# A change to a kernel

A Trainium2 kernel in Tile. Each change is traced through the code before it is run; then its result is given, and at the end why.

## The inputs

From the reference program:

~~~python
D_MODEL = 1024
BATCH = 1
SEQ = 512
DEPTH = 2
HEAD_DIM = 64
A_HEADS = 4
DILATED_PATTERNS = ((128, 1), (512, 4), (2048, 16))
WIN_BLOCK = 64
B_HEADS = 8
MLA_Q_LORA = 384
MLA_KV_LORA = 256
MLA_NOPE = 64
MLA_ROPE = 32
MLA_V = 64
ROPE_THETA = 10000.0
C_HEADS = 4
DIFF_QK = 32
DIFF_V = 64
D_FF = 2816
QUERY_BLOCK = 128
EPS = 1e-6
NEG_INF = -1e30
A_COLS = 3 * A_HEADS * HEAD_DIM
B_COLS = MLA_Q_LORA + MLA_KV_LORA + MLA_ROPE
C_COLS = 2 * (C_HEADS * 2 * DIFF_QK) + C_HEADS * DIFF_V
N_IN = A_COLS + B_COLS + C_COLS
D_MIX = A_HEADS * HEAD_DIM + B_HEADS * MLA_V + C_HEADS * DIFF_V
kernel_name = "hybrid_dilated_mla_diff_macaron_encoder"
_drawn_inputs = setup_inputs
def setup_inputs(seed: int = 0) -> dict:
    key = jax.random.key(seed)
    ks = iter(jax.random.split(key, 32))
    f32 = jnp.float32
    def dense(shape, fan_in):
        return jax.random.normal(next(ks), shape, f32) * (fan_in ** -0.5)
    def gain(shape):
        return 1.0 + 0.02 * jax.random.normal(next(ks), shape, f32)
    return {
        "x": jax.random.normal(next(ks), (BATCH, SEQ, D_MODEL), f32),
        "positions": jnp.broadcast_to(jnp.arange(SEQ, dtype=jnp.int32), (BATCH, SEQ)),
        "ffn1_norm": gain((DEPTH, D_MODEL)),
        "ffn1_w_gate": dense((DEPTH, D_MODEL, D_FF), D_MODEL),
        "ffn1_w_up": dense((DEPTH, D_MODEL, D_FF), D_MODEL),
        "ffn1_w_down": dense((DEPTH, D_FF, D_MODEL), D_FF),
        "mix_norm": gain((DEPTH, D_MODEL)),
        "w_in": dense((DEPTH, D_MODEL, N_IN), D_MODEL),
        "mla_q_norm": gain((DEPTH, MLA_Q_LORA)),
        "mla_w_uq": dense((DEPTH, MLA_Q_LORA, B_HEADS * (MLA_NOPE + MLA_ROPE)), MLA_Q_LORA),
        "mla_kv_norm": gain((DEPTH, MLA_KV_LORA)),
        "mla_w_ukv": dense((DEPTH, MLA_KV_LORA, B_HEADS * (MLA_NOPE + MLA_V)), MLA_KV_LORA),
        "diff_lambda_q1": 0.1 * jax.random.normal(next(ks), (DEPTH, DIFF_QK), f32),
        "diff_lambda_k1": 0.1 * jax.random.normal(next(ks), (DEPTH, DIFF_QK), f32),
        "diff_lambda_q2": 0.1 * jax.random.normal(next(ks), (DEPTH, DIFF_QK), f32),
        "diff_lambda_k2": 0.1 * jax.random.normal(next(ks), (DEPTH, DIFF_QK), f32),
        "diff_head_norm": gain((DEPTH, DIFF_V)),
        "w_out": dense((DEPTH, D_MIX, D_MODEL), D_MIX),
        "ffn2_norm": gain((DEPTH, D_MODEL)),
        "ffn2_w_gate": dense((DEPTH, D_MODEL, D_FF), D_MODEL),
        "ffn2_w_up": dense((DEPTH, D_MODEL, D_FF), D_MODEL),
        "ffn2_w_down": dense((DEPTH, D_FF, D_MODEL), D_FF),
        "final_norm": gain((D_MODEL,)),
    }
def setup_inputs(seed=0):
    import zlib
    import numpy as np
    out = dict(_drawn_inputs(seed))
    spreads = {}
    factors = {'ffn1_norm': 4.17,
     'mix_norm': 2.944,
     'mla_q_norm': 8.0,
     'mla_kv_norm': 8.0,
     'diff_lambda_k2': 4.032,
     'diff_head_norm': 5.375,
     'ffn2_norm': 5.408,
     'final_norm': 2.741}
    for name, (base, spread) in spreads.items():
        noise = np.random.default_rng([zlib.crc32(name.encode()), seed]).standard_normal(out[name].shape)
        drawn = base * np.exp(spread * noise) if base else spread * noise
        out[name] = __import__('jax').numpy.asarray(drawn.astype(out[name].dtype))
    for name, factor in factors.items():
        out[name] = (out[name] * factor).astype(out[name].dtype)
    return out
~~~

## The kernel

This version passes the check below. Parts that the changes do not touch are left out, as marked.

~~~python
import heapq
import math
from contextlib import ExitStack
from functools import partial
import numpy as np
import concourse.bass as bass
import concourse.tile as tile
from concourse import mybir
F32 = mybir.dt.float32
F32R = mybir.dt.float32r
I32 = mybir.dt.int32
AF = mybir.ActivationFunctionType
ALU = mybir.AluOpType
AX = mybir.AxisListType
P = 128
D = 1024
S = 512
DEPTH = 2
DFF = 2816
# ... lines 20 to 26 stand in the diff
CUT = 288
A_SLOPE = [2.0 ** -(2 * i + 1) for i in range(4)]
C_SLOPE = [2.0 ** -(2 * i + 2) for i in range(4)]
BIG = 3.0e38
G_F1, G_MIX, G_F2, G_FIN, G_Q, G_KV, G_DH = 0, 16, 32, 48, 56, 62, 66
NG = 68
C_ID, C_BONES, C_ONES, C_INV, C_SGN, C_CSC, C_ASC = 0, 128, 256, 384, 385, 386, 388
NCONST = 390
class Base:
    def __init__(self, pool, shape, dtype, name, n):
        self.pool, self.shape, self.dtype, self.name, self.n = pool, list(shape), dtype, name, n
        self.log = []
        self.users = 0
        self.tile = self.place = None
class View:
    def __init__(self, base, box, shape, cuts, plain=True):
        self.base, self.box, self.shape, self.cuts, self.plain = base, box, shape, cuts, plain
    def __getitem__(self, idx):
        if not isinstance(idx, tuple):
            idx = (idx,)
        box, shape = list(self.box), []
        dim = 0
        for d, n in enumerate(self.shape):
            i = idx[d] if d < len(idx) else slice(None)
            if isinstance(i, int):
                lo, hi = i, i + 1
            else:
                lo, hi, _ = i.indices(n)
                shape.append(len(range(*i.indices(n))))
            if self.plain:
                a = self.dims[d] if hasattr(self, "dims") else d
                box[a] = (box[a][0] + lo, box[a][0] + hi)
        v = View(self.base, box, shape, self.cuts + [lambda t: t[idx]], self.plain)
        if self.plain:
            dims = self.dims if hasattr(self, "dims") else list(range(len(self.shape)))
            v.dims = [a for d, a in enumerate(dims) if not (d < len(idx) and isinstance(idx[d], int))]
            if any(isinstance(i, slice) and i.step not in (None, 1) for i in idx):
                v.plain = False
        return v
    def _same(self, cut, shape=None, plain=None):
        v = View(self.base, self.box, self.shape if shape is None else shape, self.cuts + [cut],
                 self.plain if plain is None else plain)
# ... lines 69 to 71 left out
    def bitcast(self, dt):
        return self._same(lambda t: t.bitcast(dt))
    def rearrange(self, pattern, shape, **kw):
        return self._same(lambda t: t.rearrange(pattern, **kw), shape, False)
    def broadcast_to(self, shape):
        return self._same(lambda t: t.broadcast_to(shape), shape, False)
    def real(self):
        t = self.base.tile
        for c in self.cuts:
            t = c(t)
        return t
    def free(self):
        n = 1
# ... lines 85 to 90 stand in the diff
def overlap(a, b):
    return all(x[0] < y[1] and y[0] < x[1] for x, y in zip(a, b))
class Engine:
    def __init__(self, rec, name, nc_eng):
        self.rec, self.name, self.nc_eng = rec, name, nc_eng
    def __getattr__(self, what):
        fn = getattr(self.nc_eng, what)
        def record(*args, after=(), **kw):
            return self.rec.add(self.name, what, fn, args, kw, after)
        return record
SETS = {AF.Silu: 1, AF.Exp: 2, AF.Ln: 2, AF.Sin: 3}
HOP = {("PE", "ACT"): 140, ("PE", "DVE"): 140, ("ACT", "DVE"): 70, ("DVE", "ACT"): 70, ("ACT", "PE"): 205, ("DVE", "PE"): 200,
       ("POOL", "PE"): 90, ("ACT", "POOL"): 155, ("DVE", "POOL"): 145, ("POOL", "ACT"): 15, ("POOL", "DVE"): 15}
class Recorder:
    def __init__(self, nc, pools, sizes, window):
        self.nc = nc
        self.pools, self.sizes, self.window = pools, sizes, window
        self.ops = []
        self.n = 0
        self.hold = {}
        self.tensor = Engine(self, "PE", nc.tensor)
        self.vector = Engine(self, "DVE", nc.vector)
        self.scalar = Engine(self, "ACT", nc.scalar)
        self.gpsimd = Engine(self, "POOL", nc.gpsimd)
        self.sync = Engine(self, "DMA", nc.sync)
    def tile(self, pool, shape, dtype, name):
        self.n += 1
        b = Base(pool, shape, dtype, f"{name}_{self.n}", self.n)
        return View(b, [(0, s) for s in shape], list(shape), [])
    def cost(self, eng, what, args, kw, out):
        n = out.free() if isinstance(out, View) else 1
        psum = any(isinstance(a, View) and a.base.pool == "psum" for a in args[1:])
# ... lines 123 to 126 left out
        if eng == "DVE":
            if what in ("tensor_copy", "tensor_scalar") and not psum:
# ... lines 129 to 131 left out
            return 65 + 1.05 * n + (64 if any(isinstance(a, View) and a.free() == 1 for a in args[1:]) else 0), 60
        if eng == "ACT":
            if what == "preload_act_table_set":
                return 1283, 0
            t = (55 if psum else 95) + 0.835 * n
# ... lines 137 to 145 stand in the diff
        o.prio, o.hold = o.idx, self.hold
        views = [a for a in list(args) + list(kw.values()) if isinstance(a, View)]
        out = args[0] if args and isinstance(args[0], View) else None
        o.writes = [v for v in (out, kw.get("accum_out")) if v is not None]
        if eng == "DMA" and out is None:
            out = next(iter(views))
        o.reads = [v for v in views if not any(v is w for w in o.writes)] + list(after)
        o.dur, o.lat = self.cost(eng, what, args, kw, out)
        o.func = 2 if what == "preload_act_table_set" else SETS.get(args[2], 0) if what == "activation" else 0
        deps = set()
        for v in o.reads:
            for i, box, w in v.base.log:
                if w and overlap(box, v.box):
                    deps.add(i)
        for v in o.writes:
            for i, box, w in v.base.log:
                if overlap(box, v.box):
                    deps.add(i)
# ... lines 164 to 166 left out
        for v in o.reads:
            v.base.log.append((o.idx, v.box, False))
        for v in o.writes:
            inside = lambda box: all(y[0] <= x[0] and x[1] <= y[1] for x, y in zip(box, v.box))
            v.base.log = [e for e in v.base.log if not inside(e[1])] if v.plain else v.base.log
            v.base.log.append((o.idx, v.box, True))
        o.deps = deps
        self.ops.append(o)
        return o
    def spans(self):
        first, last = {}, {}
# ... lines 178 to 181 left out
        load = {p: np.zeros(len(self.ops) + 1, np.int32) for p in self.sizes}
# ... lines 183 to 187 left out
    def schedule(self):
# ... lines 189 to 192 left out
        for o in ops:
            waits[o.idx] = len(o.deps)
            for i in o.deps:
                outs[i].append(o.idx)
        load, first, last = self.spans()
# ... lines 198 to 200 left out
        left = {}
# ... lines 202 to 205 left out
        done = [False] * len(ops)
        oldest = 0
        table = 0
        order = []
        for o in ops:
            if not waits[o.idx]:
# ... lines 212 to 214 left out
        while nleft:
            while releases and releases[0][0] <= t:
                _, k, pool, n = heapq.heappop(releases)
# ... lines 218 to 299 left out
        return order
    def issue(self):
        for o in self.schedule():
            for b in o.bases.values():
                if b.tile is None:
                    kw = {} if b.place is None else {"tag": f"{b.pool}{b.place}"}
                    b.tile = self.pools[b.pool].tile(b.shape, b.dtype, name=b.name, **kw)
            real = lambda a: a.real() if isinstance(a, View) else a
            o.fn(*[real(a) for a in o.args], **{k: real(a) for k, a in o.kw.items()})
def slowly(steps, n):
    for _ in steps:
        for _ in range(n):
            yield
def finish(steps):
    while True:
# ... lines 315 to 318 left out
class Kern:
    def __init__(self, ctx, tc, io, out):
        self.nc = tc
        self.io = io
        self.out = out
        self.n = 0
        self.nd, self.ba = [], [[] for _ in range(4)]
        self.running = []
    def name(self, s):
        self.n += 1
        return f"{s}_{self.n}"
    def slot(self, s, dt=F32, parts=P):
# ... lines 331 to 341 stand in the diff
        return self.nc.tile("psum", [P, S], F32, s)
    def col(self, s, n=1):
        return self.nc.tile("small", [P, n], F32, s)
    def start(self, steps):
        self.running.append(steps)
    def tick(self):
        for g in list(self.running):
            if next(g, 1):
                self.running.remove(g)
    def ticking(self, steps):
        for _ in steps:
            self.tick()
    def settle(self):
        while self.running:
# ... lines 356 to 367 stand in the diff
    def load_piece(self, n):
# ... lines 369 to 380 stand in the diff
            nc.gpsimd.dma_start(t[:, 1], b[0], accum_op=ALU.add)
        elif kind == "b":
            nc.sync.dma_start(t[:, 1], b[3])
        else:
            nc.sync.dma_start(t[:, 0], b[2])
            nc.gpsimd.dma_start(t[:, 0], b[3], accum_op=ALU.add)
            nc.sync.dma_start(t[:, 1], b[1])
        return t
    def split_piece(self, n):
        nc = self.nc
# ... lines 391 to 419 stand in the diff
        mm = partial(self.nc.tensor.matmul, **kw)
        mm(ps, a[0], b[0], start=first, stop=False)
        mm(ps, a[0], b[1], start=False, stop=False)
        mm(ps, a[1], b[0], start=False, stop=last)
    class Norm:
        pass
    def norm_chunk(self, nm, src, gain, last):
        nc = self.nc
        lo = None
        if gain is not None and nm.fold:
            self.start(self.norm_fold(nm, src, gain, nm.n))
            nm.n += 1
        elif gain is not None:
            lo = self.norm_split(nm, src, gain)
        sq = self.slot("sq")
        nc.scalar.activation(sq, src, AF.Square)
# ... lines 436 to 438 left out
        if nm.acc is None:
            nm.acc = sq
        else:
            nc.gpsimd.tensor_tensor(nm.acc, nm.acc, sq, ALU.add)
# ... lines 443 to 447 left out
    def norm_split(self, nm, src, gain):
        nc = self.nc
        hi, lo = self.pair("xg")
        nc.scalar.activation(hi, src, AF.Copy, scale=gain)
        nm.xg.append((hi, lo))
        return lambda: nc.vector.scalar_tensor_tensor(lo, src, gain, hi.bitcast(F32), ALU.mult, ALU.subtract)
    def norm_fold(self, nm, src, gain, m):
        nc = self.nc
        left, right = slice(0, HS), slice(HS, S)
        g = self.slot("xg")
        nm.xg[m] = g
        nc.scalar.activation(g, src, AF.Copy, scale=gain)
# ... lines 460 to 481 left out
        t, fac, g1 = nm.t[m], nm.fac[m], nm.xg[m]
# ... lines 483 to 493 left out
        nc.scalar.copy(h, t34)
        if not nm.plain:
            nc.vector.tensor_tensor(vl, g, vh.bitcast(F32), ALU.subtract)
        yield
        nc.vector.tensor_tensor(l2, t[:, right], h2.bitcast(F32), ALU.subtract)
        nc.vector.tensor_tensor(l, t34, h.bitcast(F32), ALU.subtract)
        fac["21"], fac["22"] = (vh[:, left], vl[:, left]), (vh[:, right], vl[:, right])
        fac["T3"], fac["T4"] = (h[:, left], l[:, left]), (h[:, right], l[:, right])
    def new_norm(self, dim=D, table=False, fold=False):
        nm = Kern.Norm()
        nm.fold, nm.fac, nm.t, nm.plain, nm.n = fold, {}, {}, None, 0
        nm.xg, nm.acc, nm.r, nm.rc, nm.dim, nm.table = {} if fold else [], None, None, None, dim, table
        return nm
    def rstd_steps(self, acc, ones, dim, parts=P):
        nc = self.nc
        hi, lo = self.pair("ss")
        nc.scalar.copy(hi, acc)
        yield
        nc.vector.scalar_tensor_tensor(lo, acc, EPS * dim / parts, hi.bitcast(F32), ALU.add, ALU.subtract)
        yield
        ps = self.ps("ssq")
        nc.tensor.matmul(ps, ones, hi, start=True, stop=False)
        nc.tensor.matmul(ps, ones, lo, start=False, stop=True)
        yield
        y = self.slot("y")
        nc.scalar.activation(y, ps, AF.Ln, scale=1.0 / dim)
        nc.scalar.activation(y, y, AF.Exp, scale=-0.5)
        yield
        t = self.slot("nt")
        nc.vector.scalar_tensor_tensor(t, y, -0.5, y, ALU.mult, ALU.mult)
        nc.vector.scalar_tensor_tensor(t, ps, 1.0 / dim, t, ALU.mult, ALU.mult)
        r = self.slot("r")
# ... lines 526 to 532 stand in the diff
            yield
            (eng or nc.vector).tensor_tensor(lo, src, hi.bitcast(F32), ALU.subtract)
        else:
            nc.scalar.activation(hi, src, AF.Copy, scale=scale)
            yield
            nc.vector.scalar_tensor_tensor(lo, src, scale, hi.bitcast(F32), ALU.mult, ALU.subtract)
        return hi, lo
    def rcol_steps(self, nm):
        nc = self.nc
        while nm.r is None:
# ... lines 543 to 545 left out
        ps = self.ps("rc")
# ... lines 547 to 551 left out
        nm.rc = c
    def setup(self, blocks):
        nc, io = self.nc, self.io
        warm = self.slot("warm")
        nc.vector.memset(warm, 0.0)
        ps = self.ps("warm")
        for n in (S, S, P):
            nc.tensor.matmul(ps[:, 0:n], warm[:, 0:P], warm[:, 0:n], start=True, stop=True)
        self.gains = nc.tile("keep", [P, NG], F32, "gains")
# ... lines 561 to 573 stand in the diff
            nc.sync.dma_start(x[k], io["xT"][:, k, :])
            if k == 0:
                nc.sync.dma_start(self.gains, io["gains"])
            g = self.gains_cols(G_F1, k)
            xh, xl = self.pair("xg")
            nc.scalar.activation(xh, x[k], AF.Copy, scale=g)
# ... lines 580 to 588 stand in the diff
        self.cst = cst
        rep = nc.tile("keep", [P, 256], F32R, "rep")
        nc.vector.tensor_copy(rep, cst[:, C_BONES:C_BONES + 256])
        self.bones = rep[:, 0:P]
        self.ones = rep[:, P:2 * P]
        for k in range(KD):
            self.start(self.norm_chunk(nm, x[k], None, k == KD - 1))
        def fold():
# ... lines 597 to 599 left out
        self.start(fold())
        return nm
    def setup_angles(self):
        nc, io = self.nc, self.io
        cst = self.cst
        self.posr = nc.tile("keep", [P, S], I32, "posr")
        nc.sync.dma_start(self.posr, io["pos"].partition_broadcast(P))
        self.posc = nc.tile("keep", [P, QC], I32, "posc")
        nc.sync.dma_start(self.posc, io["posc"])
        ang = self.slot("ang")
        nc.vector.tensor_copy(ang, self.posr)
        nc.vector.tensor_scalar(ang, ang, cst[:, C_INV:C_INV + 1], None, ALU.mult)
        kk = self.slot("kk")
        magic = 1.5 * 2.0 ** 23
        nc.vector.tensor_scalar(kk, ang, 1.0 / (2 * math.pi), magic, ALU.mult, ALU.add)
        nc.vector.tensor_scalar(kk, kk, magic, None, ALU.subtract)
        c1 = 6.28125
        c2 = float(np.float32(np.floor((2 * math.pi - c1) * 2.0 ** 21) / 2.0 ** 21))
        c3 = 2 * math.pi - c1 - c2
        for c in (c1, c2, c3):
            nc.vector.scalar_tensor_tensor(ang, kk, -c, ang, ALU.mult, ALU.add)
        lim = 3.1415925
        nc.vector.tensor_scalar(ang, ang, lim, -lim, ALU.min, ALU.max)
        self.sinT = nc.tile("keep", [P, S], F32, "sinT")
        self.cosT = nc.tile("keep", [P, S], F32, "cosT")
# ... lines 625 to 628 left out
        nc.vector.tensor_scalar(self.cosT, kk, -2.0, 1.0, ALU.mult, ALU.add)
    def setup_bias(self, q):
        nc = self.nc
        d, f, nd = self.slot("di", I32), self.slot("df"), self.slot("nd")
        nc.gpsimd.tensor_tensor(d, self.posr, self.posc[:, q:q + 1].broadcast_to([P, S]), ALU.subtract)
# ... lines 634 to 637 left out
        t = nc.tile("dram", [P, S], F32, f"nd{q}")
        nc.sync.dma_start(t, nd)
        self.nd.append(t)
        for h in range(4):
            b = self.slot("bi")
            nc.sync.dma_start(b, self.io["lncm"][h, :, q, :])
            yield
            nc.gpsimd.tensor_tensor(b, b, nd, ALU.add)
            t = nc.tile("dram", [P, S], F32, f"ba{h}_{q}")
            nc.sync.dma_start(t, b)
            self.ba[h].append(t)
    def setup_all(self):
        self.setup_angles()
        for q in range(QC):
            yield
# ... lines 653 to 701 stand in the diff
        self.product(pss[0], w[0], nm.plain, range(KD - 1), 0, KD - 1)
        w.append(self.weight())
# ... lines 704 to 729 stand in the diff
        nc.vector.tensor_tensor(lo, t, hi.bitcast(F32), ALU.subtract)
    def down_steps(self, nm, m, ps, x, after):
        nc = self.nc
        t = self.slot("dt")
        nc.vector.scalar_tensor_tensor(t, ps, 0.5, nm.r, ALU.mult, ALU.mult)
        nc.vector.tensor_tensor(x, x, t, ALU.add)
        if after is None:
            nc.sync.dma_start(self.xd[m], x)
            return
        self.x[m] = x
        yield
# ... lines 741 to 754 stand in the diff
            x = {}
            def load_x(m):
                if m < KD:
                    x[m] = self.slot("x")
                    nc.sync.dma_start(x[m], xs[m])
            load_x(0)
            load_x(1)
            for m in range(KD):
                load_x(m + 2)
                if final and half == 1 and m == KD - 1:
                    self.x[m] = x[m]
# ... lines 766 to 774 stand in the diff
        c = slice(qc * P, (qc + 1) * P)
        for i, (q, k) in enumerate(terms):
            self.nc.tensor.matmul(ps, q[:, c], k, start=i == 0, stop=i == len(terms) - 1)
        return ps
    def stack(self, s, parts):
        t = self.slot(s, F32R)
        n = 0
        for src in parts:
            m = src.shape[0]
            self.nc.sync.dma_start(t[n:n + m].bitcast(F32), src.bitcast(F32))
            n += m
        return t[0:n]
    def biased_max(self, ps, bias, scale):
        p, nm = self.slot("p"), self.col("nm")
        self.nc.vector.tensor_tensor_reduce(p, ps, bias, -scale, BIG, ALU.add, ALU.min, accum_out=nm)
        return p, p, nm, -1.0
    def plain_max(self, ps):
        nm = self.col("nm")
        self.nc.vector.tensor_reduce(nm, ps, AX.X, ALU.max, negate=True)
        return None, ps, nm, 1.0
    def exp(self, e):
        p, src, nm, scale = e
        if p is None:
            p = self.slot("p")
        s = self.col("s")
        self.nc.scalar.activation(p, src, AF.Exp, bias=nm, scale=scale, accum_out=s)
        return p, s
    def new_pt(self):
        return (self.bigt("pth", [P, QC, S], F32R), self.bigt("ptl", [P, QC, S], F32R))
    def turn(self, u, pt):
        nc = self.nc
        ps = self.ps("tr")
# ... lines 807 to 811 left out
    def turned_hi(self, u):
        hi, lo, src = u["t"]
        self.nc.scalar.copy(hi, src)
    def turned_lo(self, u):
        hi, lo, src = u["t"]
# ... lines 817 to 819 left out
        ps = self.ps("av")
# ... lines 821 to 829 left out
    def put_v(self, v, kc, ps, rc):
        nc = self.nc
        src = ps.rearrange("p (a e c) -> p a e c", [P, 2, 2, 64], e=2, c=64)
        dst = v[:, :, kc, :].rearrange("p a (f c) -> p a f c", [P, 2, 4, 64], f=4)
        hi = dst[:, :, 0:4:3, :]
        lo = dst[:, :, 1:3, :]
        nc.scalar.activation(hi, src, AF.Copy, scale=rc)
# ... lines 837 to 840 left out
    def mix_blocks(self, l):
        io = self.io
# ... lines 843 to 851 left out
    def project(self, nm, act, cols=P):
        w = self.weight()
        ps = self.ps("pj")
# ... lines 855 to 875 left out
        hi, lo = self.pair(s)
# ... lines 877 to 900 left out
    def mix(self, l, nm, after):
        nc, io = self.nc, self.io
# ... lines 903 to 905 left out
        def stack_c(t, side):
            def act(x):
                hl = yield from self.split_steps(x, "cs", self.cst[:, C_CSC + t:C_CSC + t + 1] if side == "q" else None)
# ... lines 909 to 915 left out
        def stack_a(t, side):
            def act(x):
                hl = yield from self.split_steps(x, "as", self.cst[:, C_ASC + t:C_ASC + t + 1] if side == "q" else None)
# ... lines 919 to 964 left out
        def fill():
# ... lines 966 to 1019 left out
        def head_a(h):
            def load(u):
# ... lines 1022 to 1027 left out
        def head_c(h):
            pr, odd = divmod(h, 2)
            def load(u):
# ... lines 1031 to 1062 left out
        def prep_pair(pr):
# ... lines 1064 to 1070 left out
            qe = self.slot("qe")
# ... lines 1072 to 1078 left out
            ke = self.slot("ke")
            nc.vector.tensor_tensor(ke, ps, nkv.r, ALU.mult)
            sq, sk = self.split_steps(qe, "qe", eng=nc.gpsimd), self.split_steps(ke, "ke", eng=nc.gpsimd)
# ... lines 1082 to 1084 left out
            qe, ke = finish(sq), finish(sk)
# ... lines 1086 to 1102 left out
        def post(u):
            kind, pr = u["pair"]
# ... lines 1105 to 1121 left out
            into = None
            if kind == "b":
                if pr % 2 == 0:
                    bt["mx"] = self.bigt("mx", [P, 2, 2, S], F32R)
                into = bt["mx"][:, pr % 2, 0], bt["mx"][:, pr % 2, 1]
            mixed[k] = yield from self.split_steps(o, "mx", eng=None if kind == "c" else nc.gpsimd, into=into)
        pairs = [("c", 0), ("c", 1), ("a", 0), ("a", 1)] + [("b", i) for i in range(4)]
        units = []
        for kind, pr in pairs:
# ... lines 1131 to 1137 left out
        at = lambda j: units[j] if 0 <= j < n else None
# ... lines 1139 to 1175 left out
        order = T["order"]
# ... lines 1177 to 1191 left out
            ps = self.ps("po")
# ... lines 1193 to 1199 left out
    def run(self):
        nc, g = self.nc, self.gains_cols
        blocks = []
        self.slow = set()
# ... lines 1204 to 1208 left out
        nm = self.setup(blocks)
# ... lines 1210 to 1218 left out
        for l in range(DEPTH):
# ... lines 1220 to 1225 left out
            if l + 1 < DEPTH:
# ... lines 1227 to 1230 left out
    def finale(self, nm):
        nc = self.nc
        last = KD - 1
        gain = [self.gains_cols(G_FIN, k) for k in range(KD)]
        sums = []
        halves = [slice(0, CUT), slice(CUT, S)]
        def after(m):
            sq = self.slot("sq")
# ... lines 1239 to 1241 left out
            if m:
                (nc.gpsimd if m < last - 2 else nc.vector).tensor_tensor(sums[0], sums[0], sq, ALU.add)
            else:
                sums.append(sq)
            if m == last - 2:
                nc.scalar.preload_act_table_set("natural_log_exp_and_others", after=[sq])
            if m == last - 1:
                yield
                hi, lo = self.pair("ss")
                nc.scalar.copy(hi, sums[0])
                nc.vector.scalar_tensor_tensor(lo, sums[0], EPS * D / P, hi.bitcast(F32), ALU.add, ALU.subtract)
                yield
                sums[:] = [self.ps("ssq") for _ in halves]
                for ps, hv in zip(sums, halves):
# ... lines 1256 to 1270 stand in the diff
                nc.vector.scalar_tensor_tensor(t[:, hv], ps[:, hv], 0.5, nm.r[:, hv], ALU.mult, ALU.mult)
                nc.vector.tensor_tensor(x[:, hv], x[:, hv], t[:, hv], ALU.add)
                nc.scalar.activation(sq[:, hv], x[:, hv], AF.Square)
                nc.tensor.matmul(ssq[:, hv], self.cst[:, C_ONES:C_ONES + P], sq[:, hv], start=False, stop=True)
                nc.scalar.activation(y[:, hv], ssq[:, hv], AF.Ln, scale=1.0 / D)
                nc.scalar.activation(y[:, hv], y[:, hv], AF.Exp, scale=-0.5)
                nc.vector.scalar_tensor_tensor(nt[:, hv], y[:, hv], -0.5, y[:, hv], ALU.mult, ALU.mult)
                nc.vector.scalar_tensor_tensor(nt[:, hv], ssq[:, hv], 1.0 / D, nt[:, hv], ALU.mult, ALU.mult)
                nc.vector.scalar_tensor_tensor(r[:, hv], nt[:, hv], 1.5, y[:, hv], ALU.add, ALU.mult)
            outs = [self.bigt("out", [P, 4, S]) for _ in range(2)]
            for hv in halves:
                for k in range(KD):
                    o, x = outs[k // 4][:, k % 4, hv], self.x[k][:, hv]
                    if k < last:
                        (nc.gpsimd if k in (0, 2) else nc.vector).tensor_tensor(o, x, r[:, hv], ALU.mult)
                    else:
                        nc.vector.scalar_tensor_tensor(o, x, gain[k], r[:, hv], ALU.mult, ALU.mult)
                    if k % 2:
                        nc.sync.dma_start(self.out[:, k - 1:k + 1, hv], outs[k // 4][:, k % 4 - 1:k % 4 + 1, hv])
# ... lines 1290 to 1297 stand in the diff
        pool = lambda name, bufs, **kw: ctx.enter_context(tc.tile_pool(name=name, bufs=bufs, **kw))
        pools = {"keep": pool("keep", 1)}
        for name in SIZES:
            pools[name] = pool(name, 1, **({"space": bass.MemoryType.PSUM} if name == "psum" else {}))
        pools["dram"] = pool("dram", 1, space=bass.MemoryType.DRAM)
        rec = Recorder(tc.nc, pools, SIZES, WINDOW)
        Kern(None, rec, io, out).run()
        rec.issue()
def host_layout(inp):
    f = {k: np.asarray(v) for k, v in inp.items()}
    ca = np.ascontiguousarray
    a = {}
    a["xT"] = ca(f["x"][0].T.reshape(KD, P, S).transpose(1, 0, 2))
    pos = f["positions"].astype(np.int32, copy=False)
    a["pos"] = ca(pos.reshape(1, S))
    a["posc"] = ca(pos.reshape(QC, P).T)
    def gu(w):
# ... lines 1315 to 1321 stand in the diff
    a["wf"] = ca(np.stack([w[..., c:c + P] for c in feats], axis=1))
    a["wva"] = ca(np.concatenate([w[..., 512:768], w[..., 1408:1440]], axis=-1))
    a["wvc"] = ca(w[..., 1952:2208])
    uq = f["mla_w_uq"].reshape(DEPTH, 3, P, 8, 96)
    nope = uq[..., :64].reshape(DEPTH, 3, P, 4, P)
    rope = uq[..., 64:].reshape(DEPTH, 3, P, 2, P)
    a["wuq"] = ca(np.concatenate([nope, rope], axis=3).transpose(0, 2, 3, 1, 4))
    ukv = f["mla_w_ukv"].reshape(DEPTH, 2, P, 8, 128)
    a["wkvn"] = ca(ukv[..., :64].reshape(DEPTH, 2, P, 4, P).transpose(0, 2, 3, 1, 4))
    a["wkvv"] = ca(ukv[..., 64:].reshape(DEPTH, 2, P, 512).transpose(0, 2, 1, 3))
    a["wo"] = ca(f["w_out"].reshape(DEPTH, KD, P, KD, P).transpose(0, 3, 2, 1, 4))
    def cols(v):
        return v.reshape(-1, P).T
    dh = f["diff_head_norm"]
    a["gains"] = ca(np.concatenate([
        cols(f["ffn1_norm"]), cols(f["mix_norm"]), cols(f["ffn2_norm"]), cols(f["final_norm"]),
        cols(f["mla_q_norm"]), cols(f["mla_kv_norm"]), np.concatenate([dh, dh], axis=1).T], axis=1))
    a["lams"] = ca(np.concatenate([f["diff_lambda_q1"], f["diff_lambda_k1"],
                                   f["diff_lambda_q2"], f["diff_lambda_k2"]], axis=1))
    c = np.zeros((P, NCONST), np.float32)
    p = np.arange(P)
    c[:, C_ID:C_ID + P] = np.eye(P)
    c[:, C_BONES:C_BONES + P] = (p[:, None] // 64) == (p[None, :] // 64)
    c[:, C_ONES:C_ONES + P] = 1.0
    inv = np.float32(10000.0) ** (-np.arange(16, dtype=np.float32) / np.float32(16))
    c[:, C_INV] = inv[p % 16]
    c[:, C_SGN] = np.where(p % 32 < 16, -1.0, 1.0)
# ... lines 1349 to 1352 left out
    d = np.abs(np.arange(S)[:, None] - np.arange(S)[None, :])
# ... lines 1354 to 1358 left out
def kernel(**inputs):
# ... lines 1360 to 1362 left out
    arrays, io = {}, {}
    for name, a in host_layout(inputs).items():
        arrays[f"in_{name}_dram"] = a
        io[name] = nc.dram_tensor(f"in_{name}_dram", a.shape, mybir.dt.from_np(a.dtype), kind="ExternalInput").ap()
# ... lines 1367 to 1372 left out
~~~

## The check

Each version is built for the chip and then run in the instruction-level simulator with its race detector on. The run must end, and the outputs must be finite and agree with the reference within bounds. A version can fail by a data race, a semaphore race, a deadlock, NaN or inf, wrong values, a read of memory that it has not written, or a refusal by the build. The simulator fills memory that was never written with NaN and refuses most reads of bytes that still belong to an earlier tile. Tile gives a tile its slot at its first write; tiles of one tag take their slots in the order in which the code first writes them, while other ready work may be reordered; a deadlock over slots is found when the kernel is built. The race detector takes semaphore waits and drains, with what follows from them, as order. Queue order serves between TensorE's matmuls and transposes, except in the row-tile case below; on another engine it does not order a compute instruction's write after an earlier compute instruction's read, whatever the distance. It also counts as data races, when nothing orders them, two engines on one PSUM bank and 32-partition quadrant, reads included; two matmuls from different row tiles of one tiling mode into one bank and quadrant; and two Pool instructions in which different Q7 cores both read or both write the same 16 partitions, the cores being counted from each operand's start partition. A wait on an engine's compute instruction covers its earlier compute instructions. Most reads of SBUF or PSUM bytes last written under another tensor's name are refused, padding included.

## Change 1, to the kernel above

~~~diff
--- before.py
+++ after.py
@@ -20,7 +20,7 @@
 KD = D // P
 QC = S // P
 NJ = DFF // P
-HJ = NJ // 2
+NH = (12, 10)
 HD = KD // 2
 HS = S // 2
 EPS = 1e-6
@@ -85,6 +85,11 @@
         for s in self.shape[1:]:
             n *= s
         return n
+class Rows:
+    def __init__(self, n, tiles):
+        self.n, self.tiles = n, tiles
+    def __getitem__(self, idx):
+        return self.tiles[idx[1] // self.n][(idx[0], idx[1] % self.n) + tuple(idx[2:])]
 class Op:
     __slots__ = ("idx", "eng", "fn", "args", "kw", "dur", "lat", "reads", "writes", "deps", "waits", "outs",
                  "start", "end", "func", "prio", "bases", "hold", "who")
@@ -137,9 +142,9 @@
             return t + (180 if "accum_out" in kw else 93 if isinstance(kw.get("scale"), View) else 0), 60
         if eng == "POOL":
             if what == "dma_start":
-                return 1000, 3000
+                return 900, 4200
             return (120 + 1.08 * n if what == "tensor_scalar" else 145 + 2.11 * n), 60
-        return max(650, out.shape[0] * 4 * n / 360), 2000
+        return max(650, out.shape[0] * 4 * n / 360), 2600
     def add(self, eng, what, fn, args, kw, after):
         o = Op()
         o.idx, o.eng, o.fn, o.args, o.kw = len(self.ops), eng, fn, args, kw
@@ -331,11 +336,13 @@
         return self.nc.tile("slots", [parts, S], dt, s)
     def pair(self, s):
         return self.slot(s + "h", F32R), self.slot(s + "l", F32R)
-    def duo(self, s, shape=(P, 2, S), dt=F32R):
-        return self.nc.tile("duo", list(shape), dt, s)
-    def dpair(self, s):
-        t = self.duo(s)
-        return t[:, 0], t[:, 1]
+    def rows(self, s, shape, dt=F32R):
+        n = 1
+        for d in shape[2:]:
+            n *= d
+        n = min(S // n, shape[1])
+        return Rows(n, [self.nc.tile("slots", [P, min(n, shape[1] - i)] + list(shape[2:]), dt, s)
+                        for i in range(0, shape[1], n)])
     def bigt(self, s, shape, dt=F32):
         return self.nc.tile("big", shape, dt, s)
     def ps(self, s):
@@ -356,12 +363,16 @@
             self.tick()
     def stream(self, blocks):
         self.pieces = []
+        self.loads = []
         for n, b in enumerate(blocks):
+            at = len(self.pieces)
             if isinstance(b, tuple):
-                b = [b[1][:, i // 2, HD * (i % 2):HD * (i % 2) + HD] for i in range(4)]
-                self.pieces += [(kind, b) for kind in "abcd"]
+                bs = [[w[:, i // 2, HD * (i % 2):HD * (i % 2) + HD] for i in range(4)] for w in b]
+                self.pieces += [(kind, b) for kind in "abcd" for b in bs]
+                self.loads += [at + i for i in (0, 1, 4, 5, 2, 3, 6, 7)]
             else:
                 self.pieces.append(("slow" if n in self.slow else "", b))
+                self.loads.append(at)
         self.raw = {}
         self.halves = {}
         self.nload = self.nsplit = self.nget = 0
@@ -369,12 +380,13 @@
         nc = self.nc
         kind, b = self.pieces[n]
         if kind in ("", "slow"):
-            t = self.duo("wr", b.shape, F32)
-            nc.sync.dma_start(t, b)
+            t = self.rows("wr", b.shape, F32)
+            for i, a in enumerate(t.tiles):
+                nc.sync.dma_start(a, b[:, t.n * i:t.n * i + a.shape[1]])
             return t
         if kind == "d":
             return None
-        t = self.duo("wr", (P, 2, HD, P), F32)
+        t = self.rows("wr", (P, 2, HD, P), F32)
         if kind == "a":
             nc.sync.dma_start(t[:, 0], b[0])
             nc.sync.dma_start(t[:, 1], b[2])
@@ -391,29 +403,36 @@
         kind = self.pieces[n][0]
         t = self.raw[n]
         if kind == "b":
-            nc.vector.tensor_tensor(t[:, 0], self.raw[n + 1][:, 0], self.raw[n - 1][:, 0], ALU.add)
+            nc.vector.tensor_tensor(t[:, 0], self.raw[n + 2][:, 0], self.raw[n - 2][:, 0], ALU.add)
         elif kind == "d":
-            t = self.duo("wr", (P, 1, HD, P), F32)
-            nc.vector.tensor_tensor(t[:, 0], self.raw[n - 2][:, 0], self.raw[n - 1][:, 1], ALU.add)
-        hi, lo = self.duo("wh", t.shape), self.duo("wl", t.shape)
-        nc.scalar.copy(hi, t)
-        (nc.gpsimd if kind == "slow" else nc.vector).tensor_tensor(lo, t, hi.bitcast(F32), ALU.subtract)
+            t = self.rows("wr", (P, 1, HD, P), F32)
+            nc.vector.tensor_tensor(t[:, 0], self.raw[n - 4][:, 0], self.raw[n - 2][:, 1], ALU.add)
+        hi, lo = (Rows(t.n, [self.nc.tile("slots", a.shape, F32R, s) for a in t.tiles]) for s in ("wh", "wl"))
+        for a, h, l in zip(t.tiles, hi.tiles, lo.tiles):
+            nc.scalar.copy(h, a)
+            (nc.gpsimd if kind == "slow" else nc.vector).tensor_tensor(l, a, h.bitcast(F32), ALU.subtract)
         self.halves[n] = (hi, lo)
     def advance(self, ahead=1):
-        while self.nload < len(self.pieces) and self.nload < self.nget + T["load"]:
-            self.raw[self.nload] = self.load_piece(self.nload)
+        while self.nload < len(self.pieces):
+            n = self.loads[self.nload]
+            if self.nload >= self.nget + T["load" if self.pieces[n][0] in tuple("abcd") else "plainload"]:
+                break
+            if n not in self.raw:
+                self.raw[n] = self.load_piece(n)
             self.nload += 1
-        fold = self.pieces[min(self.nget, len(self.pieces) - 1)][0] in "abcd" and self.pieces[self.nget][0]
-        while self.nsplit < self.nload and self.nsplit < self.nget + 1 + (T["split"] if fold else ahead):
-            if self.pieces[self.nsplit][0] == "b" and self.nload < self.nsplit + 2:
-                break
-            if self.nsplit not in self.halves:
-                self.split_piece(self.nsplit)
+        fold = self.pieces[self.nget][0] in tuple("abcd")
+        while self.nsplit < len(self.pieces) and self.nsplit < self.nget + 1 + (T["split"] if fold else ahead):
+            n = self.nsplit
+            if n not in self.halves:
+                kind = self.pieces[n][0]
+                if any(m not in self.raw for m in ((n, n + 2) if kind == "b" else (n,))):
+                    break
+                self.split_piece(n)
             self.nsplit += 1
     def weight(self, ahead=1):
         self.advance(ahead)
         w = self.halves.pop(self.nget)
-        self.raw.pop(self.nget - 3, None)
+        self.raw.pop(self.nget - 6, None)
         self.nget += 1
         return w
     def mm3(self, ps, a, b, first, last, **kw):
@@ -526,7 +545,7 @@
         nc.vector.scalar_tensor_tensor(r, t, 1.5, y, ALU.add, ALU.mult)
         return r
     def split_steps(self, src, s, scale=None, eng=None, into=None):
-        hi, lo = into or (self.pair(s) if s in ("qe", "ke") else self.dpair(s))
+        hi, lo = into or (self.pair(s))
         nc = self.nc
         if scale is None:
             nc.scalar.copy(hi, src)
@@ -561,13 +580,13 @@
         nm = self.new_norm(table=True, fold=True)
         self.stream(blocks)
         src = self.pieces[0][1]
-        t = self.duo("wr", src.shape, F32)
-        hi, lo = self.duo("wh", t.shape), self.duo("wl", t.shape)
-        def part(c):
-            nc.sync.dma_start(t[:, c], src[:, c])
-            nc.scalar.copy(hi[:, c], t[:, c])
-            nc.vector.tensor_tensor(lo[:, c], t[:, c], hi[:, c].bitcast(F32), ALU.subtract)
-        part(slice(0, 2))
+        t, hi, lo = self.rows("wr", src.shape, F32), self.rows("wh", src.shape), self.rows("wl", src.shape)
+        def part(i, c):
+            a, h, l = (v.tiles[i][:, c] for v in (t, hi, lo))
+            nc.sync.dma_start(a, src[:, HD * i + c.start:HD * i + c.stop])
+            nc.scalar.copy(h, a)
+            nc.vector.tensor_tensor(l, a, h.bitcast(F32), ALU.subtract)
+        part(0, slice(0, 2))
         x = [self.slot("x") for _ in range(KD)]
         nm.plain = []
         for k in range(KD):
@@ -580,9 +599,9 @@
             nc.vector.scalar_tensor_tensor(xl, x[k], g, xh.bitcast(F32), ALU.mult, ALU.subtract)
             nm.plain.append((xh, xl))
             if k == 0:
-                part(slice(2, KD))
+                part(0, slice(2, HD))
+                part(1, slice(0, HD))
         self.raw[0], self.halves[0] = t, (hi, lo)
-        self.nload = self.nsplit = 1
         cst = nc.tile("keep", [P, NCONST], F32, "cst")
         nc.sync.dma_start(cst, io["consts"])
         self.ident = cst[:, C_ID:C_ID + P]
@@ -653,49 +672,73 @@
             yield from self.setup_bias(q)
     def ffn_blocks(self, l, f):
         out = []
-        for h in range(2):
-            for j in range(HJ):
-                w = self.io["wgu"][l, f, h * HJ + j]
-                out += [w[:, 0], w[:, 1]] if (l, f, h) == (0, 0, 0) and j < T["plain"] else [("gu", w)]
+        for h, n in enumerate(NH):
+            at = sum(NH[:h])
+            for j in range(at, at + n, 2):
+                w = [self.io["wgu"][l, f, j + i] for i in range(2)]
+                out += [v[:, i] for v in w for i in range(2)] if (l, f, j) == (0, 0, 0) else [tuple(w)]
             for m in range(KD):
-                out.append(self.io["wdn"][l, f, h, m, :, 0:6])
-                out.append(self.io["wdn"][l, f, h, m, :, 6:11])
+                out += [self.io["wdn"][l, f, m, :, k:min(k + 4, at + n)] for k in range(at, at + n, 4)]
         return out
     def product(self, ps, w, rhs, ks, first, last, i0=0):
         for k in ks:
             self.mm3(ps, (w[0][:, k - i0, :], w[1][:, k - i0, :]), rhs[k], k == first, k == last)
             if k % 2:
                 self.tick()
-    def folded(self, ps, w, i, nm, fac, first):
-        for k in range(HD):
-            while fac not in nm.fac.get(k, ()):
-                self.tick()
-            self.mm3(ps[:, 0:HS], (w[0][:, i, k, :], w[1][:, i, k, :]), nm.fac[k][fac],
-                     first and k == 0, k == HD - 1, skip_group_check=not first)
-        self.tick()
+    def folded(self, ps, ws, i, nm, fac, new):
+        for n, w in enumerate(ws):
+            for k in range(HD):
+                while fac not in nm.fac.get(k, ()):
+                    self.tick()
+                self.mm3(ps[:, HS * n:HS * n + HS], (w[0][:, i, k, :], w[1][:, i, k, :]), nm.fac[k][fac],
+                         new and n == k == 0, k == HD - 1, skip_group_check=not (new and n == 0))
+            self.tick()
     def gate_up(self, nm, hi, lo):
         nc = self.nc
-        left, right = slice(0, HS), slice(HS, S)
         r1, r7, r2 = (self.ps("gu") for _ in range(3))
-        s1, s2, u, t = (self.slot(n) for n in ("s1", "s2", "u", "t1"))
-        w = self.weight()
+        s1, s7, s2, ul, ur, tl = (self.slot(n) for n in ("s1", "s7", "s2", "u", "u", "t1"))
+        two = lambda: [self.weight(), self.weight()]
+        w = two()
         self.folded(r1, w, 0, nm, "11", True)
-        nc.scalar.copy(s1[:, left], r1[:, left])
+        nc.scalar.copy(s1, r1)
         self.folded(r7, w, 1, nm, "T3", True)
-        nc.scalar.copy(s1[:, right], r7[:, left])
-        w = self.weight()
+        nc.scalar.copy(s7, r7)
+        w = two()
         self.folded(r1, w, 0, nm, "T2", False)
-        nc.scalar.copy(s2[:, left], r1[:, left])
+        nc.scalar.copy(s2, r1)
         self.folded(r7, w, 1, nm, "T4", False)
-        nc.vector.tensor_tensor(u[:, left], r7[:, left], s2[:, left], ALU.add)
-        w = self.weight()
+        nc.vector.tensor_tensor(ul, r7, s2, ALU.add)
+        w = two()
         self.folded(r1, w, 0, nm, "T1", False)
-        nc.vector.tensor_tensor(u[:, right], r1[:, left], s1[:, right], ALU.add)
+        nc.vector.tensor_tensor(ur, r1, s7, ALU.add)
         self.folded(r2, w, 1, nm, "21", True)
-        nc.vector.tensor_tensor(t[:, left], r2[:, left], s1[:, left], ALU.add)
-        w = self.weight()
+        nc.vector.tensor_tensor(tl, r2, s1, ALU.add)
+        w = two()
         self.folded(r1, w, 0, nm, "22", False)
-        self.start(self.gate_steps(nm, r1, t, u, hi, lo))
+        self.start(self.gate_steps(nm, (tl, r1), (ul, ur), hi, lo))
+    def gate_steps(self, nm, t, u, hi, lo):
+        nc = self.nc
+        by_tile = lambda a: a.rearrange("p (j s) -> p j s", [P, 2, HS], j=2)
+        while nm.r is None:
+            yield
+        tl, r1 = t
+        tr = self.slot("t1")
+        r = by_tile(nm.r)
+        for h, (a, b) in reversed(list(enumerate(((tl, tl), (tr, r1))))):
+            nc.vector.tensor_tensor(by_tile(a), by_tile(b), r[:, h:h + 1].broadcast_to([P, 2, HS]), ALU.mult)
+        yield
+        nc.scalar.activation(tl, tl, AF.Silu)
+        nc.scalar.activation(tr, tr, AF.Silu)
+        yield
+        for h, a in enumerate((tl, tr)):
+            nc.vector.scalar_tensor_tensor(a, u[h], -1.0, a, ALU.mult, ALU.mult)
+        yield
+        half = [slice(0, HS), slice(HS, S)]
+        for h, a in enumerate((tl, tr)):
+            nc.scalar.copy(hi[:, :, half[h]], by_tile(a))
+        yield
+        for h, a in enumerate((tl, tr)):
+            nc.vector.tensor_tensor(lo[:, :, half[h]], by_tile(a), hi[:, :, half[h]].bitcast(F32), ALU.subtract)
     def gate_up_plain(self, nm, hi, lo):
         w = [self.weight()]
         pss = [self.ps("gu"), self.ps("gu")]
@@ -704,26 +747,17 @@
         self.product(pss[1], w[1], nm.plain, range(KD - 1), 0, KD - 1)
         for g in range(2):
             self.product(pss[g], w[g], nm.plain, [KD - 1], 0, KD - 1)
-        self.start(self.gate_steps(nm, pss[0], None, pss[1], hi, lo))
-    def gate_steps(self, nm, r1, t, u, hi, lo):
-        nc = self.nc
-        left, right = slice(0, HS), slice(HS, S)
+        self.start(self.gate_steps_plain(nm, pss, hi, lo))
+    def gate_steps_plain(self, nm, pss, hi, lo):
+        nc = self.nc
         while nm.r is None:
             yield
-        plain = t is None
-        if plain:
-            t = self.slot("t1")
-            nc.vector.tensor_tensor(t, r1, nm.r, ALU.mult)
-        else:
-            nc.vector.tensor_tensor(t[:, right], r1[:, left], nm.r[:, right], ALU.mult)
-            nc.vector.tensor_tensor(t[:, left], t[:, left], nm.r[:, left], ALU.mult)
+        t = self.slot("t1")
+        nc.vector.tensor_tensor(t, pss[0], nm.r, ALU.mult)
         yield
         nc.scalar.activation(t, t, AF.Silu)
         yield
-        if plain:
-            nc.vector.tensor_tensor(t, u, t, ALU.mult)
-        else:
-            nc.vector.scalar_tensor_tensor(t, u, -1.0, t, ALU.mult, ALU.mult)
+        nc.vector.tensor_tensor(t, pss[1], t, ALU.mult)
         yield
         nc.scalar.copy(hi, t)
         yield
@@ -741,14 +775,18 @@
         yield from after(m)
     def ffn(self, nm, xs, after, task=None, final=None):
         nc = self.nc
-        for half in range(2):
+        for half, nh in enumerate(NH):
             hh = [self.bigt("hh", [P, 4, S], F32R) for _ in range(3)]
             hl = [self.bigt("hl", [P, 4, S], F32R) for _ in range(3)]
-            h = [(hh[k // 4][:, k % 4, :], hl[k // 4][:, k % 4, :]) for k in range(HJ)]
-            for j in range(HJ):
+            h = [(hh[k // 4][:, k % 4, :], hl[k // 4][:, k % 4, :]) for k in range(nh)]
+            for j in range(0, nh, 2):
                 if j == 4 and task and half == 0:
                     self.start(slowly(task, 6))
-                (self.gate_up_plain if nm.plain and half == 0 and j < T["plain"] else self.gate_up)(nm, *h[j])
+                if nm.plain and half == j == 0:
+                    self.gate_up_plain(nm, *h[0])
+                    self.gate_up_plain(nm, *h[1])
+                else:
+                    self.gate_up(nm, hh[j // 4][:, j % 4:j % 4 + 2, :], hl[j // 4][:, j % 4:j % 4 + 2, :])
             if half == 1:
                 nm.xg = nm.fac = nm.t = nm.plain = None
                 xs = [self.xd[m] for m in range(KD)]
@@ -766,9 +804,9 @@
                     final(h)
                     return
                 ps = self.ps("dn")
-                for c in range(2):
+                for c in range(0, nh, 4):
                     w = self.weight()
-                    self.product(ps, w, h, range(6 * c, 6 + 5 * c), 0, HJ - 1, 6 * c)
+                    self.product(ps, w, h, range(c, min(c + 4, nh)), 0, nh - 1, c)
                 self.start(self.down_steps(nm, m, ps, x[m], after if half == 1 else None))
     def scores(self, terms, qc):
         ps = self.ps("sc")
@@ -1256,15 +1294,15 @@
                     nc.tensor.matmul(ps[:, hv], self.ones, hi[:, hv], start=True, stop=False)
                     nc.tensor.matmul(ps[:, hv], self.ones, lo[:, hv], start=False, stop=False)
         def final(h):
-            ws = [self.weight() for _ in range(2)]
+            ws = [self.weight() for _ in range(0, len(h), 4)]
             x = self.x[last]
             t, sq, y, nt, r = (self.slot(s) for s in ("dt", "sq", "y", "nt", "r"))
             for i, hv in enumerate(halves):
                 ps = self.ps("dn")
-                for k in range(HJ):
-                    w = ws[k // 6]
-                    self.mm3(ps[:, hv], (w[0][:, k % 6, :], w[1][:, k % 6, :]), [a[:, hv] for a in h[k]],
-                             k == 0, k == HJ - 1)
+                for k in range(len(h)):
+                    w = ws[k // 4]
+                    self.mm3(ps[:, hv], (w[0][:, k % 4, :], w[1][:, k % 4, :]), [a[:, hv] for a in h[k]],
+                             k == 0, k == len(h) - 1)
                     self.tick()
                 self.settle()
                 ssq = sums[i]
@@ -1290,8 +1328,8 @@
         self.ffn(nm, self.xd, after, final=final)
     def gains_cols(self, base, k):
         return self.gains[:, base + k:base + k + 1]
-T = {'plain': 2, 'load': 6, 'split': 2, 'offs': (1, 3, 5, 6), 'fill': (3, 3, 3, 2, 2, 2, 1), 'v': 18, 'pairs': (22, 32, 40), 'tl': 1, 'po': 2, 'grp': 2, 'yst': 2, 'pool': (4, 5, 11, 17, 19, 21, 23, 25), 'cstt': 3, 'psc': 0, 'order': (0, 6, 1, 3, 7, 4, 2, 5)}
-SIZES = {'slots': 49, 'duo': 13, 'big': 6, 'psum': 8, 'small': 24}
+T = {'load': 12, 'split': 3, 'plainload': 6, 'offs': (1, 3, 5, 6), 'fill': (3, 3, 3, 2, 2, 2, 1), 'v': 18, 'pairs': (22, 32, 40), 'tl': 1, 'po': 2, 'grp': 2, 'yst': 2, 'pool': (4, 5, 11, 17, 19, 21, 23, 25), 'cstt': 3, 'psc': 0, 'order': (0, 6, 1, 3, 7, 4, 2, 5)}
+SIZES = {'slots': 75, 'big': 6, 'psum': 8, 'small': 24}
 WINDOW = {'PE': 600, 'ACT': 250, 'DVE': 400, 'POOL': 1200, 'DMA': 250}
 def emit(tc, io, out):
     with ExitStack() as ctx, tc.manual_schedule():
@@ -1315,7 +1353,7 @@
         return w.reshape(DEPTH, KD, P, NJ, P).transpose(0, 3, 2, 1, 4)
     a["wgu"] = ca(np.stack([np.stack([gu(f[n + "_w_gate"]), gu(f[n + "_w_up"])], axis=3)
                             for n in ("ffn1", "ffn2")], axis=1))
-    a["wdn"] = ca(np.stack([f[n + "_w_down"].reshape(DEPTH, 2, HJ, P, KD, P).transpose(0, 1, 4, 3, 2, 5)
+    a["wdn"] = ca(np.stack([f[n + "_w_down"].reshape(DEPTH, NJ, P, KD, P).transpose(0, 3, 2, 1, 4)
                             for n in ("ffn1", "ffn2")], axis=1))
     w = f["w_in"].reshape(DEPTH, KD, P, -1).transpose(0, 2, 1, 3)
     feats = [0, 128, 256, 384] + [768 + P * i for i in range(5)] + [1440 + P * i for i in range(4)]
~~~

### Trace

1. Hunks in order.
   - `HJ` becomes `NH = (12, 10)`.
   - `Rows` appears, splitting a weight into 2 KiB tiles. Cost numbers move.
   - `duo`/`dpair` go and `rows` arrives on pool "slots".
   - `stream` makes eight pieces per pair of j, with a load order. `load_piece`, `split_piece`, `advance` and `weight` follow (indices n±2, n-4, pop at -6).
   - `split_steps` uses `pair`. `setup` loads piece 0 in parts.
   - `ffn_blocks` yields pairs and down blocks of 4 rows.
   - `folded` writes both 256-column halves of a bank. `gate_up` and `gate_steps` treat two j tiles at once; the plain path is separate.
   - `ffn` loops j by 2 and the down product steps c by 4. `final` follows.
   - Constants: slots 49 to 75, duo gone. Host `wdn` layout changes.

2. Space. Old: 49·2 KiB + 13·4 KiB = 150 KiB. New: 75·2 KiB = 150 KiB. No growth.

3. Shapes. For wdn, `reshape(DEPTH, NJ, P, KD, P).transpose(0, 3, 2, 1, 4)` stacked on axis 1 gives (DEPTH, 2, KD, P, NJ, P), so `[l, f, m, :, k:k+4]` is [P,4,P]. At = 0 gives k = 0, 4, 8. At = 12 gives 12, 16, 20, the last of 2 rows. `rows` gives n = 4 or 2, and `w[0][:, k - i0, :]` stays in tile 0. Folded pieces (P,2,4,P) give n = 1, two tiles, and i selects the tile. Plain [P,8,P] gives two tiles of 4. All agree with their readers.

4. Stream indices. Pieces are a0 a1 b0 b1 c0 c1 d0 d1 at 0..7; loads run 0,1,4,5,2,3,6,7. b0 (2) adds raw[4] = c0 and raw[0] = a0. d0 (6) adds raw[2] = b0 tile 0 and raw[4] = c0 tile 1. Is any popped too soon? raw[2] goes at nget = 8, after d0's split at nget 6 or earlier. d has its key in `raw`, with value None, so the membership test holds. Piece 0 is already in `raw` and `halves`, so it is skipped. This closes.

5. PSUM in `folded`. Only n = 0, k = 0 has start=True. The Trainium skill's PSUM page says first_mm clears the bits of the whole bank on the written quadrants, so n = 1's first matmul overwrites columns 256..511 and later ones add. Could the list scheduler put an n = 1 matmul before that start? The boxes do not overlap, so the printed dependency loops add no edge. n = 0's weights and its matmuls have lower indices and the same factors; the choice itself is in left-out lines. This stays a small risk only.

6. Values in `gate_steps`. r1 holds [tile j | tile j+1] for one sequence half. tl multiplies `r[:, 0:1]` and tr multiplies `r[:, 1:2]`, with ul = r7 + s2 and ur = r1 + s7, as before the change per half. Copies to s1, s2 and s7 read the full bank, so later PE writes depend on them. This closes.

7. Dependencies in this recorder exist only toward operations already recorded: `for i, box, w in v.base.log`. Are h's `lo` rows recorded before the down product reads them? `gate_steps` is a generator, started after the last `folded` tick; `start` only appends. With nm.r set:
   - tick 1 records the two multiplies
   - tick 2 Silu
   - tick 3 the scalar_tensor_tensor
   - tick 4 `nc.scalar.copy(hi...)`
   - tick 5 the `lo` subtract

   So five ticks are needed.

8. Ticks in `product` come after odd k only.
   - Passing code, 11 tiles: k = 10 is recorded after ticks at 1, 3, 5, 7, 9, which is five. Enough exactly.
   - New half 0, nh = 12: the last pair is j = 10, first read at k = 10, again after five ticks. Enough.
   - New half 1, nh = 10: the last pair is j = 8, so rows 8 and 9. For m = 0, c = 0 gives ticks at 1, 3; c = 4 gives ticks at 5, 7. Then c = 8 calls `weight()`, which has no tick, and records k = 8. Four ticks have passed.

   Is there another tick between? After the j loop come the nm resets, `xs`, `load_x`, `self.ps("dn")` and `self.weight()`; `advance`, `load_piece` and `split_piece` contain no tick. None closes it.

9. Follow the read. At k = 8 `mm3` records `mm(ps, a[0], b[1], ...)` with b[1] = `hl[2][:, 0, :]`. k = 9 follows before its own tick and reads `hl[2][:, 1, :]`. `hl` in half 1 is a fresh `bigt`, and `hl[2]` covers only tiles 8..11, so its only writer is this last pair's `lo` subtract. Its log is empty, so the matmul gets no edge to a writer.

   The fifth tick, after k = 9, then records the write, whose loop over `o.writes` adds a dependency on the logged reads. The write is therefore ordered after the matmul on every schedule. Rows 8 and 9 of lo are read before anything writes them under this tile's name; the bytes in the "big" slot are unwritten or an earlier hh/hl/other tile's. The `hi` rows are recorded at tick 4 and are fine. Could nm.r being late matter? It would only add yields.

10. The same happens in each ffn's second half, first met at layer 0, ffn1, m = 0. In the final ffn the m = 0 product still runs the ordinary path. Remaining places: the plain path keeps its five steps but stands early in half 0, with many ticks after it. `final` reads h at m = 7, long after. `part(1, slice(0, HD))` writes tile 1 before its use. These close.

11. Weighing. The bank-order question of step 5 is only possible; the slot pressure of the deeper prefetch cannot be counted from the printed lines. The read of `hl[2]` before its writer is certain, because the recorder itself fixes that order. The forecast is a refused read of memory not written by its tile. A build-time refusal of the unwritten tile is the lesser alternative.

Verdict before the run: it reads memory that it has not written, or goes out of bounds (chance of passing: 4 in 100).

### Result

The version read memory that it had not written, or went out of bounds.

~~~text
RuntimeError: Attempt to read data for sbuf tensor hl_537_4044 (id: 800) accessed memory that's potentially conflicting with
  - hh_46_1699 (line 311, 
~~~

## Trying a fix

Steps 7 to 9 found this fault: `hl_537_4044` is an `hl` tile, most likely `hl[2]`, read before its writer, on bytes last held by `hh_46_1699`. The message is cut after line 311. A repair must record the `lo` subtracts by the fourth tick, for every second half.

~~~diff
--- before.py
+++ after.py
@@ -737,5 +737,4 @@
         for h, a in enumerate((tl, tr)):
             nc.scalar.copy(hi[:, :, half[h]], by_tile(a))
-        yield
         for h, a in enumerate((tl, tr)):
             nc.vector.tensor_tensor(lo[:, :, half[h]], by_tile(a), hi[:, :, half[h]].bitcast(F32), ALU.subtract)
~~~

`gate_steps` now records the `hi` copies and the `lo` subtracts in its fourth step. With `NH` 10 the ticks after k = 1, 3, 5 and 7 therefore record both before k = 8, and with 12 there is one to spare. No tile is added. The recording order shifts slightly, so the list schedule may differ. The bank-start order of step 5, and values that this read hid, remain the main risks. Chance of passing: 84 in 100.

The patched version passed the check.

The pass confirms that recording the `lo` subtracts with the `hi` copies, in the fourth step, gives the matmuls of k = 8 and 9 their edge; the patched version was not run on a chip. It cures the fault and gives up one `yield` of spacing in the recorded order. "A repair must record the `lo` subtracts by the fourth tick" is too strict: a further `self.tick()` before `product` reaches k = 8 would also serve.

## Why change 1 failed

The rule is the recorder's: `for i, box, w in v.base.log` makes edges only to operations already recorded, so a tick count stands in for a dependency. Before the change, five ticks preceded the read of the last tile, exactly the number of steps in `gate_steps`. The refusal comes from the check. By the code a chip would be harmed too: nothing makes the matmul wait for the later write, so m = 0 would sum stale data (not run).

The trace in hindsight. The forecast was right, and steps 7 to 9 decided it. Recounted, the passing kernel gets five ticks before k = 10, and so does half 0 with 12 tiles. The 150 KiB on both sides, the piece indices and the pop at `nget - 6` hold as well. Step 5 left the order of the two halves in `folded` open, because the scheduler's choice and some dependency lines are left out. The patched version leaves that body alone and passes, so in the order built here it does no harm; no printed line forces that order, and another schedule may choose a different one. The slot pressure left open in step 11 did not stop the build, and the build refusal named there did not occur.

To carry over. When a change regroups work whose writes are recorded by ticked generators, recount the ticks between starting the last generator and the first read for every loop length, since this recorder gives a read no edge to a write recorded later.
